# Attention output projection (`o_proj`): operand sums formed on chip from resident tiles, and a new order for its seven Strassen-Winograd products

A Trainium2 kernel in Tile, reviewed for correctness before it was run.

## The reference

~~~python
import jax, jax.numpy as jnp
from jax import lax
import numpy as np
D_MODEL = 1024
BATCH = 1
SEQ = 1024
DEPTH = 2
N_MIXERS = 2
HEAD_DIM = 64
N_Q_HEADS = D_MODEL // HEAD_DIM
N_KV_HEADS = N_Q_HEADS // 4
GROUP = N_Q_HEADS // N_KV_HEADS
Q_DIM = N_Q_HEADS * HEAD_DIM
KV_DIM = N_KV_HEADS * HEAD_DIM
QKV_DIM = Q_DIM + 2 * KV_DIM
WINDOW = 128
BLOCK = 128
ROT_DIM = HEAD_DIM // 4
ROPE_THETA = 500000.0
NEG_INF = -1e30
HGRN_DK = 128
HGRN_HEADS = D_MODEL // HGRN_DK
HGRN_DV = D_MODEL // HGRN_HEADS
CHUNK = 64
D_FF = 4 * D_MODEL
NORM_EPS = 1e-5
N_ATTN_LAYERS = (DEPTH + N_MIXERS - 1) // N_MIXERS
N_HGRN_LAYERS = DEPTH // N_MIXERS
kernel_name = "hybrid_swa_sink_hgrn2_sqrelu"
def rmsnorm(x, gain):
    xf = x.astype(jnp.float32)
    y = xf * lax.rsqrt(jnp.mean(jnp.square(xf), axis=-1, keepdims=True) + NORM_EPS)
    return (y * gain.astype(jnp.float32)).astype(x.dtype)
def rotary_tables(positions):
    inv_freq = ROPE_THETA ** (-jnp.arange(0, ROT_DIM, 2, dtype=jnp.float32) / ROT_DIM)
    ang = positions.astype(jnp.float32)[..., None] * inv_freq
    return jnp.cos(ang), jnp.sin(ang)
def apply_partial_rotary(x, cos, sin):
    half = ROT_DIM // 2
    cos = cos.astype(x.dtype)
    sin = sin.astype(x.dtype)
    x1 = x[..., :half]
    x2 = x[..., half:ROT_DIM]
    return jnp.concatenate([x1 * cos - x2 * sin, x2 * cos + x1 * sin, x[..., ROT_DIM:]], axis=-1)
def sliding_window_attention(h, positions, w_qkv, b_qkv, sinks, w_o):
    bsz, seq, _ = h.shape
    nb = seq // BLOCK
    qkv = h @ w_qkv + b_qkv
    q = qkv[..., :Q_DIM].reshape(bsz, seq, N_KV_HEADS, GROUP, HEAD_DIM)
    k = qkv[..., Q_DIM:Q_DIM + KV_DIM].reshape(bsz, seq, N_KV_HEADS, HEAD_DIM)
    v = qkv[..., Q_DIM + KV_DIM:].reshape(bsz, seq, N_KV_HEADS, HEAD_DIM)
    cos, sin = rotary_tables(positions)
    q = apply_partial_rotary(q, cos[:, :, None, None, :], sin[:, :, None, None, :])
    k = apply_partial_rotary(k, cos[:, :, None, :], sin[:, :, None, :])
    qb = q.reshape(bsz, nb, BLOCK, N_KV_HEADS, GROUP, HEAD_DIM)
    def band(t):
        tp = jnp.pad(t, ((0, 0), (BLOCK, 0), (0, 0), (0, 0)))
        tp = tp.reshape(bsz, nb + 1, BLOCK, N_KV_HEADS, HEAD_DIM)
        return jnp.concatenate([tp[:, :-1], tp[:, 1:]], axis=2)
    kb = band(k)
    vb = band(v)
    scores = jnp.einsum('bnqkgd,bnskd->bnkgqs', qb, kb).astype(jnp.float32) * (HEAD_DIM ** -0.5)
    qi = jnp.arange(BLOCK)[:, None]
    kj = jnp.arange(2 * BLOCK)[None, :]
    delta = qi + BLOCK - kj
    key_pos = jnp.arange(nb)[:, None, None] * BLOCK + kj[None] - BLOCK
    mask = (delta >= 0) & (delta < WINDOW) & (key_pos >= 0)
    scores = jnp.where(mask[None, :, None, None], scores, NEG_INF)
    sink = sinks.astype(jnp.float32).reshape(1, 1, N_KV_HEADS, GROUP, 1, 1)
    m = jnp.maximum(jnp.max(scores, axis=-1, keepdims=True), sink)
    e = jnp.exp(scores - m)
    probs = e / (jnp.sum(e, axis=-1, keepdims=True) + jnp.exp(sink - m))
    out = jnp.einsum('bnkgqs,bnskd->bnqkgd', probs.astype(vb.dtype), vb)
    return out.reshape(bsz, seq, Q_DIM) @ w_o
def hgrn2_recurrence(h, lower_bound, w_in, g_norm, w_o):
    bsz, seq, _ = h.shape
    nc = seq // CHUNK
    q, f, i, g = jnp.split(h @ w_in, 4, axis=-1)
    q = jax.nn.silu(q.astype(jnp.float32))
    lb = lower_bound.astype(jnp.float32)
    forget = lb + (1.0 - lb) * jax.nn.sigmoid(f.astype(jnp.float32))
    k = 1.0 - forget
    log_f = jnp.log(forget)
    def to_chunks(t, d):
        return t.reshape(bsz, nc, CHUNK, HGRN_HEADS, d).transpose(1, 0, 3, 2, 4)
    xs = (to_chunks(q, HGRN_DK), to_chunks(k, HGRN_DK),
          to_chunks(i.astype(jnp.float32), HGRN_DV), to_chunks(log_f, HGRN_DK))
    causal = jnp.tril(jnp.ones((CHUNK, CHUNK), dtype=bool))
    def chunk_step(state, inp):
        qc, kc, vc, lc = inp
        b = jnp.cumsum(lc, axis=2)
        o_inter = jnp.einsum('bhtd,bhde->bhte', qc * jnp.exp(b), state)
        diff = b[:, :, :, None, :] - b[:, :, None, :, :]
        decay = jnp.exp(jnp.where(causal[None, None, :, :, None], diff, -jnp.inf))
        scores = jnp.einsum('bhtd,bhtsd,bhsd->bhts', qc, decay, kc)
        o_intra = jnp.einsum('bhts,bhse->bhte', scores, vc)
        b_last = b[:, :, -1]
        new_state = jnp.exp(b_last)[..., None] * state + jnp.einsum(
            'bhsd,bhse->bhde', kc * jnp.exp(b_last[:, :, None, :] - b), vc)
        return new_state, o_inter + o_intra
    state0 = jnp.zeros((bsz, HGRN_HEADS, HGRN_DK, HGRN_DV), jnp.float32)
    _, o = lax.scan(chunk_step, state0, xs)
    o = o.transpose(1, 0, 3, 2, 4).reshape(bsz, seq, HGRN_HEADS * HGRN_DV)
    o = rmsnorm(o, g_norm) * jax.nn.silu(g.astype(jnp.float32))
    return o.astype(h.dtype) @ w_o
def sqrelu_mlp(h, w_up, w_down):
    return jnp.square(jax.nn.relu(h @ w_up)) @ w_down
def setup_inputs(seed: int = 0) -> dict:
    key = jax.random.key(seed)
    ks = jax.random.split(key, 16)
    f32 = jnp.float32
    def nrm(k, shape, scale):
        return jax.random.normal(k, shape, f32) * scale
    x = jax.random.normal(ks[0], (BATCH, SEQ, D_MODEL), f32)
    positions = jnp.broadcast_to(jnp.arange(SEQ, dtype=jnp.int32)[None, :], (BATCH, SEQ))
    return {
        "x": x,
        "positions": positions,
        "mix_norm": 1.0 + nrm(ks[1], (DEPTH, D_MODEL), 0.02),
        "mlp_norm": 1.0 + nrm(ks[2], (DEPTH, D_MODEL), 0.02),
        "final_norm": 1.0 + nrm(ks[3], (D_MODEL,), 0.02),
        "attn_w_qkv": nrm(ks[4], (N_ATTN_LAYERS, D_MODEL, QKV_DIM), D_MODEL ** -0.5),
        "attn_b_qkv": nrm(ks[5], (N_ATTN_LAYERS, QKV_DIM), 0.02),
        "attn_sinks": nrm(ks[6], (N_ATTN_LAYERS, N_Q_HEADS), 0.5),
        "attn_w_o": nrm(ks[7], (N_ATTN_LAYERS, Q_DIM, D_MODEL), Q_DIM ** -0.5),
        "hgrn_w_in": nrm(ks[8], (N_HGRN_LAYERS, D_MODEL, 4 * D_MODEL), D_MODEL ** -0.5),
        "hgrn_g_norm": 1.0 + nrm(ks[9], (N_HGRN_LAYERS, HGRN_HEADS * HGRN_DV), 0.02),
        "hgrn_w_o": nrm(ks[10], (N_HGRN_LAYERS, HGRN_HEADS * HGRN_DV, D_MODEL), D_MODEL ** -0.5),
        "hgrn_lower_bounds": nrm(ks[11], (DEPTH, HGRN_HEADS * HGRN_DK), 0.1),
        "mlp_w_up": nrm(ks[12], (DEPTH, D_MODEL, D_FF), D_MODEL ** -0.5),
        "mlp_w_down": nrm(ks[13], (DEPTH, D_FF, D_MODEL), D_FF ** -0.5),
    }
def reference(x, positions, mix_norm, mlp_norm, final_norm, attn_w_qkv, attn_b_qkv, attn_sinks,
              attn_w_o, hgrn_w_in, hgrn_g_norm, hgrn_w_o, hgrn_lower_bounds, mlp_w_up, mlp_w_down):
    lbs = jnp.cumsum(jax.nn.softmax(hgrn_lower_bounds.astype(jnp.float32), axis=0), axis=0)
    lbs = lbs - lbs[0:1]
    for layer in range(DEPTH):
        j = layer // N_MIXERS
        h = rmsnorm(x, mix_norm[layer])
        if layer % N_MIXERS == 0:
            y = sliding_window_attention(h, positions, attn_w_qkv[j], attn_b_qkv[j],
                                         attn_sinks[j], attn_w_o[j])
        else:
            y = hgrn2_recurrence(h, lbs[layer], hgrn_w_in[j], hgrn_g_norm[j], hgrn_w_o[j])
        x = x + y.astype(x.dtype)
        h = rmsnorm(x, mlp_norm[layer])
        x = x + sqrelu_mlp(h, mlp_w_up[layer], mlp_w_down[layer]).astype(x.dtype)
    return rmsnorm(x, final_norm)
_drawn_inputs = setup_inputs
def setup_inputs(seed=0):
    import zlib
    import numpy as np
    out = dict(_drawn_inputs(seed))
    spreads = {}
    factors = {'mix_norm': 4.24,
     'final_norm': 8.943,
     'attn_sinks': 37.87,
     'hgrn_g_norm': 22.663,
     'hgrn_lower_bounds': 8.0,
     'mlp_norm': 5.717}
    for name, (base, spread) in spreads.items():
        noise = np.random.default_rng([zlib.crc32(name.encode()), seed]).standard_normal(out[name].shape)
        drawn = base * np.exp(spread * noise) if base else spread * noise
        out[name] = __import__('jax').numpy.asarray(drawn.astype(out[name].dtype))
    for name, factor in factors.items():
        out[name] = (out[name] * factor).astype(out[name].dtype)
    return out
~~~

## The kernel before

This version passed the check below.

Parts that the change does not touch are left out, as marked.

~~~python
import heapq
from contextlib import ExitStack
import numpy as np
import concourse.bass as bass
import concourse.tile as tile
from concourse import mybir
from concourse.masks import make_identity
F32 = mybir.dt.float32
F32R = mybir.dt.float32r
I32 = mybir.dt.int32
AF = mybir.ActivationFunctionType
ALU = mybir.AluOpType
AX = mybir.AxisListType
P = 128
T = 1024
D = 1024
KT = D // P
NH = 2
TH = T // NH
FF = 4096
MT = FF // P
EPS = 1e-5
N_PAR = 6 * KT
NHQ = 16
NG = 4
HD = 64
ROT = 16
NBLK = T // P
BPH = NBLK // NH
NEG = -1e30
INV_FREQ = [float(v) for v in np.float32(500000.0) ** (-np.arange(0, ROT, 2, dtype=np.float32) / np.float32(ROT))]
MAGIC = 12582912.0
TWO_PI = (6.28125, 2029.0 / 2**20, 2 * np.pi - 6.28125 - 2029.0 / 2**20)
PI_DOWN = float(np.float32(3.1415925))
BUFS = {"a": 60, "t": 18, "m": 6, "sm": 8, "wr": 6, "wh": 5, "wl": 5, "p": 4, "q": 4}
CH = 64
QB = 32
LEVELS = 5
NCH = 16
HOMES = "aaaaaaaaaaaa"
K_SPANS = ((-1, 3), (2, 6), (5, 8))
# ... lines 42 to 63 left out
class Buf:
# ... lines 65 to 72 left out
    def conflicts(self, part, writes):
        for k in self.keys(part):
            if k in self.writer:
                yield self.writer[k]
            if writes:
                yield from self.readers.get(k, ())
    def note(self, op, part, writes):
        if not writes:
# ... lines 81 to 87 left out
    def handle(self):
        if self.tile is None:
            tag = f"{self.tag}_{self.slot}"
            self.tile = self.pool.tile(self.shape, self.dtype, tag=tag, name=self.name, bufs=1)
# ... lines 92 to 97 left out
ENGINES = ("SP", "PE", "ACT", "DVE", "Pool")
LATENCY = {
# ... lines 100 to 105 left out
WEIGH = 1.0
DRAIN = {"whole": 200.0, "columns": 200.0}
LOAD, STORE = 4200.0,3200.0
SUM = 6400.0
HALF = {"ACT": 125.0, "DVE": 105.0}
READERS = {"ACT": "DVE", "DVE": "ACT"}
TABLES = {AF.Sqrt: "sqrt", AF.Sin: "sin", AF.Exp: "exp", AF.Tanh: "exp"}
WAIT = 0.5
FIRST = {"SP": 700.0, "PE": 850.0, "ACT": 700.0, "DVE": 800.0, "Pool": 800.0}
TABLE, REUSE, PASSES = 1283.0, 200.0, 4
FULL = {512: 227.3, 256: 119.8}
LEAD = 100
BEHIND = 120
PAIR = slice(0, TH // 2), slice(TH // 2, TH)
WARM = 9
EVACUATE = 100
HK = KT // 2
INNER = 4, 4
FIRSTS = 2, 2
ORDER, AHEAD, HELD = (1, 5, 2, 6, 3, 7, 4), 2, (3, 7, 4)
class Schedule:
# ... lines 127 to 267 left out
    def backward(self, done):
# ... lines 269 to 309 left out
        for bufs in self.tags.values():
            bufs.sort(key=lambda b: min(place[op] for op in b.users))
    def order(self):
        best = None
        for k in range(PASSES):
# ... lines 315 to 324 left out
    def issue(self, lay_out):
        ops = self.order()
        lay_out()
        for op in ops:
            op.ways[op.engine][0]()
class Net:
    def __init__(self, ctx, tc, io):
# ... lines 332 to 335 left out
        self.pool = ctx.enter_context(tc.tile_pool(name="sb", bufs=1))
        self.pp = ctx.enter_context(tc.tile_pool(name="ps", bufs=1, space=bass.MemoryType.PSUM))
        self.dram = ctx.enter_context(tc.tile_pool(name="dr", bufs=1, space=bass.MemoryType.DRAM))
# ... lines 339 to 357 left out
    def tile(self, tag, bufs, shape, dt, pool=None):
        self.n += 1
        return self.s.tile(pool or self.pool, bufs, list(shape), dt, tag, f"{tag}{self.n}")
    def const(self, shape, dt=F32):
        return self.tile(f"c{self.n}", 1, shape, dt)
    def a(self, dt=F32, shape=(P, TH)):
        return self.tile("a", BUFS["a"], shape, dt)
    def t(self, dt=F32, shape=(P, TH), tag="t"):
        return self.tile(tag, BUFS[tag], shape, dt)
    def psum(self, tag="p"):
        return self.tile(tag, BUFS[tag], (P, TH), F32, self.pp)
# ... lines 369 to 374 left out
    def keep(self, v):
        d = self.tile(f"d{self.n}", 1, (P, TH), F32, self.dram)
# ... lines 377 to 432 left out
    def raw(self, src):
        r = self.tile("wr", BUFS["wr"], (P, TH), F32)
        self.dma(r, src, 4 * P * TH)
        return r
    def weight_split(self, z, first=0, engines=("ACT",), parts=False):
        hi, lo = (self.tile(tag, BUFS[tag], (P, TH), F32R) for tag in ("wh", "wl"))
# ... lines 439 to 468 left out
    def sum_squares(self, tiles, n=TH):
# ... lines 470 to 476 left out
        return acc
    def token_rstd(self, acc, inner=1.0, outer=1.0, n=TH, keep=False, more=(), busy=(0, 0)):
        ps = self.psum("q")
        nb = n // P
# ... lines 481 to 496 left out
        self.stt(z, v, -0.5 * outer, z, ALU.mult, ALU.mult, 4)
        if keep:
            y, r = self.const((P, BPH)), y
        else:
# ... lines 501 to 503 left out
    def lay_out(self):
        for v in (self.par, self.ones, self.ident, self.prev_mask, self.mean, self.eps, self.neg, *self.square[:1]):
            v.buf.handle()
        for tag in ("a", "t", "wr", "wh", "wl"):
            for k in range(BUFS[tag]):
                self.pool.tile([P, TH], F32, tag=f"{tag}_{k}", name=f"{tag}_first{k}", bufs=1)
# ... lines 510 to 533 left out
    def square_relu(self, m, hf, c, psum):
# ... lines 535 to 539 left out
        else:
# ... lines 541 to 545 left out
            self.s.add({"ACT": (on_act, 2 * (94 + TH * 0.834) + 150)}, [c], [c])
        self.hid[m, hf] = self.keep(r)
    def gained(self, which, kt, hf):
        u = self.t()
# ... lines 550 to 555 left out
    def begin(self, which):
        self.b, self.u = {k: [] for k in range(1, 8)}, []
        for kt in range(KT):
            u = self.gained(which, kt, 0)
            self.b[1 + kt // HK].append(self.split(u))
            self.u.append(self.keep(u))
            yield
    def finish(self, which, upper_first=False, keep=False):
        x, t, q01, q11 = self.b, [], [], []
        self.u3, self.u5 = [], []
# ... lines 566 to 569 left out
        def lower():
            for j in range(HK):
# ... lines 572 to 574 left out
                x[5].append(self.split(t[j]))
                if keep:
                    self.u5.append(self.keep(t[j]))
        def upper():
            for j in range(HK):
                q11.append(self.gained(which, j + HK, 1))
                x[3].append(self.split(q11[j]))
                if keep:
                    self.u3.append(self.keep(q11[j]))
        for part in (upper, lower) if upper_first else (lower, upper):
            part()
# ... lines 586 to 592 left out
        for j in range(HK):
            z = stored(j + HK)
            self.tt("any", z, z, t[j], ALU.subtract)
            x[4].append(self.split(z))
            if keep:
                self.u4.append(self.keep(z))
        return x
    def mlp_first(self, layer):
        self.layer, self.hid, self.y = layer, {}, {}
        yield from self.begin(2 + layer)
        if not layer:
            self.weigh(0)
    def mlp_second(self):
        self.first = [self.pair_first(m) for m in range(FIRSTS[self.layer])]
        x = self.finish(2 + self.layer, keep=True)
        if not self.layer:
            self.weigh(1)
        return x
    def product(self, ps, w, x, start, n=TH):
        more = {} if start else {"skip_group_check": True}
        for j in range(HK):
            c = slice(j * P, j * P + P)
            self.mm3(ps, (w[0][:, c], w[1][:, c]), x[j], start and j == 0, j == HK - 1, n, **more)
    def strassen_weights(self, first, second, done=(), inner=()):
# ... lines 617 to 622 left out
        self.tt("any", s4, a[0, 1], s2, ALU.subtract)
        order = [(1, a[0, 0]), (5, s1), (2, a[0, 1]), (6, s2), (3, s4), (7, s3), (4, a[1, 1])]
        order = [(name, z) for name, z in order if name not in done]
        own = {2: a[0, 1], 3: s4, 5: s1}
        for leaf, rows, names, places in inner:
            if rows:
                up, low = (z if isinstance(z, View) else own[z] if isinstance(z, int) else self.raw(z) for z in rows)
                upper, lower = self.t(tag="m"), self.t(tag="m")
                L, R = slice(0, 2 * P), slice(2 * P, TH)
# ... lines 632 to 636 left out
            for name, place in zip(names, places):
                order.insert(place, ((leaf, name), self.rows[leaf][name]))
        self.fourth, self.fifth = s4, s1
        w = {name: self.weight_split(z, 2 * P * (isinstance(name, tuple) and name[1] == "4")) for name, z in order}
        self.s.lead = 0
        return w
    def inner_operands(self, own, kept, homes, stream=False):
# ... lines 644 to 648 left out
        L, R = slice(0, 2 * P), slice(2 * P, TH)
# ... lines 650 to 660 left out
        if not homes:
            for name, parts in list(x.items()):
                x[name] = [self.tile(f"d{self.n}", 1, (P, TH), F32, self.dram) for _ in range(2)]
# ... lines 664 to 681 left out
    def inner_products(self, leaf, w, x, sums, steps, fresh=()):
        main, side = (self.psum()[:, : 2 * P] for _ in range(2))
        L, R = slice(0, 2 * P), slice(2 * P, TH)
# ... lines 685 to 708 left out
    def pair_first(self, m):
# ... lines 710 to 713 left out
        main, own, u1 = self.psum("q"), self.psum(), self.t()
        self.product(main, w[0], self.b[1], True)
        self.copy(u1, main)
        self.product(own, w[1], self.b[2], True)
        self.tt("DVE", u1, own, u1, ALU.add)
        self.square_relu(m, 0, u1, False)
        return main
    def pair(self, m, x, leaves):
# ... lines 722 to 751 left out
        if leaves:
            if not begun:
                self.product(main, w[1], x[1], True)
                u1 = read(main)
                self.sums[2].append((m, u1))
# ... lines 757 to 763 left out
        elif not begun:
            own = self.psum()
            self.product(main, w[1], x[1], True)
            u1 = read(main)
            self.product(own, w[2], x[2], True)
            self.tt("DVE", u1, own, u1, ALU.add)
            self.square_relu(m, 0, u1, False)
        between(0)
        if not leaves:
            self.product(side, w[5], x[5], True)
            p5 = read(side)
        elif odd:
# ... lines 776 to 780 left out
        between(1)
        self.product(main, w[6], x[6], False)
        u2 = read(main)
        if leaves:
# ... lines 785 to 789 left out
        else:
            self.product(side, w[3], x[3], False)
            self.tt("DVE", u2, side, u2, ALU.add)
            self.square_relu(m, 1, u2, False)
        between(2)
        if leaves and last:
            u3 = self.t()
            z4 = self.inner_products(4, w, self.quarters[4], [self.sums[4][-1][1], u3], ((1, 2), (6,), (5, 7), (3, 4)))
            next(z4)
        self.product(main, w[7], x[7], False)
        if leaves and last:
            next(z4)
# ... lines 802 to 811 left out
        if not leaves:
            self.product(main, w[4], x[4], False)
            self.square_relu(m + half, 0, main, True)
            return
# ... lines 816 to 833 left out
    def mlp(self, cut):
        x = self.mlp_second()
        for m in range(MT // 2):
# ... lines 837 to 844 left out
            if self.layer and m == 1:
                self.weigh(0)
                self.weigh(1)
        yield from self.down(cut)
    def hidden(self, i, hf, p):
        z = self.t()
# ... lines 851 to 979 left out
    def rope_tables(self):
# ... lines 981 to 1014 left out
        for z in (self.trig[0], self.trig[1], minus):
            d = self.tile(f"d{self.n}", 1, (P, n), F32, self.dram)
# ... lines 1017 to 1031 left out
    def attention_constants(self):
        self.sink = self.const((P, NHQ))
        self.dma(self.sink, self.io["sinks"].partition_broadcast(P), 4 * P * NHQ)
        W = NG * HD
# ... lines 1036 to 1048 left out
        self.dk = self.tile(f"d{self.n}", 1, (2 * NG * HD, T), F32, self.dram)
        self.dq = {(hf, gp): self.tile(f"d{self.n}", 1, (NHQ * HD, TH), F32, self.dram) for hf in range(NH) for gp in range(2)}
# ... lines 1051 to 1110 left out
            if K_SPANS[i][0] < 0:
                for z in self.ks[i]:
                    self.memset(z[:, :P].bitcast(F32).only((-1, 0), (-1, HD)), 0.0, "Pool", late)
                for z in self.kl[i]:
                    self.memset(z[:HD, :P].bitcast(F32).only(-1), 0.0, "Pool", late)
        return self.ks[i], self.kl[i]
    def first_loads(self):
        ahead = []
        self.s.lead = LEAD
        self.x = [[None] * NH for _ in range(KT)]
        self.op("ACT", self.nc.scalar.dma_start, [self.par], [self.io["par"]], 100, self.par, self.io["par"], tail=3000.0)
        for kt in range(KT):
            if kt < BUFS["wr"]:
                c = kt % 2 * TH
                ahead.append(self.raw(self.io["wqkv"][0, kt // 2][:, c : c + TH]))
            x = self.x[kt][0] = self.a()
            if kt:
                self.dma(x, self.io["x"][0, kt], 4 * P * TH)
            else:
                for i, c in enumerate(PAIR):
                    self.dma(x[:, c].only(i), self.io["x"][0, kt][:, c], 4 * P * TH // 2)
        self.s.lead = 0
        return ahead
    def qkv(self, hf, h, r, ahead=()):
        W = NG * HD
        shares, tables = [self.a() for _ in range(2)], None
        for cg in range(3):
            if cg == 0:
                kp, vp = ([self.psum() for _ in range(2)] for _ in range(2))
            else:
                qp = [self.psum() for _ in range(4)]
            for kt in range(KT):
                self.s.lead = LEAD
                c = kt % 2 * TH
                known = cg == 0 and kt < len(ahead)
                raw = ahead[kt] if known else self.raw(self.io["wqkv"][cg, kt // 2][:, c : c + TH])
                start = kt == cg == hf == 0
                w = self.weight_split(raw, engines=("DVE", "ACT") if start else ("ACT",), parts=start)
                self.s.lead = 0
                hh, hl = h[kt]
                first, last = kt == 0, kt == KT - 1
                for b in range(BPH if cg == 0 else 0):
                    tok = slice(b * P, b * P + P)
                    hi = hh[:, tok].only(b // 2) if start else hh[:, tok]
                    self.mm3(vp[b // 2][:, b % 2 * W : b % 2 * W + W], (hi, hl[:, tok]), tuple(z[:, :W].only(0) if start else z[:, :W] for z in w), first and b % 2 == 0,
                             last, W, skip_group_check=True)
                sides = w if cg else [z[:, W:] for z in w]
                for m, ps in enumerate(qp if cg else kp):
                    self.mm3(ps, tuple(z[:, m * P : m * P + P] for z in sides), (hh, hl), first, last)
                yield
            if cg == 0:
                total = self.spread(r)
                for z, scale in zip(shares, (1.0, HD**-0.5)):
                    self.act(z, total, AF.Copy, scale=scale)
                self.keys(hf, kp, shares[0], self.table(hf, True))
                for b in range(BPH):
                    self.value(hf * BPH + b, vp[b // 2][:, b % 2 * W : b % 2 * W + W], r[:, b : b + 1])
                tables = self.table(hf, False)
            else:
                for m, ps in enumerate(qp):
                    self.queries(hf, cg - 1, m, ps, shares[1], tables)
    def value(self, n, ps, r):
        W = NG * HD
        if n % 2 == 0:
            self.v.append(self.a(F32, (P, 2, W)))
        v = self.v[n // 2][:, n % 2].only(n)
        self.stt(v, ps, r, self.bias_v, ALU.mult, ALU.add, W)
        if n % 2 == 0:
            self.dv.append(self.a(F32, (P, 2, W)))
        if n:
            before = self.v[(n - 1) // 2][:, (n - 1) % 2].only(n - 1)
            self.tt("any", self.dv[n // 2][:, n % 2].only(n), v, before, ALU.subtract, W)
    def attend(self, hf, out):
        blocks = range(hf * BPH, hf * BPH + BPH)
        for gp in range(NG // 2):
            stacks = [[self.a(F32R) for _ in range(4)] for _ in range(2)]
            for k, z in enumerate(sum(stacks, [])):
                self.dma(z.bitcast(F32), self.dq[hf, gp][k * P : k * P + P], 4 * P * TH, late=1000.0)
            for e in range(2):
                g = 2 * gp + e
                for j in range(2):
                    out[g, j] = self.a()
                sign = 1.0 if hf == gp else -1.0
                for n in blocks[::4]:
                    parts = []
                    for b in range(n, n + 4):
                        parts.append(self.attend_block(g, b, stacks[e]))
                        yield
                    self.values(g, n, parts, out, sign)
    def values(self, g, n, parts, out, sign):
        both = [y for block in parts for y, v in block]
        po = [self.psum("q").rearrange("p (h s) -> p h s", h=2) for _ in range(2)]
        for b, block in enumerate(parts):
            for k, (y, v) in enumerate(block):
                for rr in range(2):
                    self.mm(po[b // 2][rr * HD : rr * HD + HD, :, b % 2 * P : b % 2 * P + P], v, y[:, 2 * rr : 2 * rr + 2],
                            k == 0, k == len(block) - 1, 2 * P, 2.0, "columns", both)
        for b in range(2):
            for j in range(2):
                self.act(out[g, j][:, b * 2 * P : b * 2 * P + 2 * P].only(n + 2 * b), po[b][:, j], AF.Copy, 2 * P, scale=sign)
    def attend_block(self, g, n, stacks):
        i = (n >= 3) + (n >= 6)
        c = slice((n - 1 - K_SPANS[i][0]) * P, (n + 1 - K_SPANS[i][0]) * P)
        tok = slice((n % BPH) * P, (n % BPH) * P + P)
        ks, kl = self.ks[i][g].only(*((m, k) for m in (n - 1, n) for k in (0, HD))), self.kl[i][g].only(n - 1, n, "o")
        m = self.t(F32, (P, 4, P + 2), "m")
        self.ts("Pool", m[:, :, P : P + 1], self.sink[:, 4 * g : 4 * g + 4].unsqueeze(2), 1.0, None, ALU.mult, None, 4)
        scores = [self.psum("q").rearrange("p (h s) -> p h s", h=2) for _ in range(2)]
        for h in range(4):
            self.mm(scores[h // 2][:, h % 2], stacks[h][:, tok], ks[:, c], h % 2 == 0, False, 2 * P)
        for h in range(4):
            self.mm(scores[h // 2][:, h % 2], stacks[h][:, tok], kl[:, c], False, h % 2 == 1, 2 * P)
        for jj, ps in enumerate(scores):
            mj = m[:, 2 * jj : 2 * jj + 2, :P].only(jj)
            self.copy(mj, ps[:, :, P:], 2 * P)
            prev = ps[:, :, :P] if n else self.neg.unsqueeze(2).to_broadcast([P, 2, P])
            mask = self.prev_mask.unsqueeze(1).to_broadcast([P, 2, P])
            self.op("DVE", self.nc.vector.copy_predicated, [mj], [mask, prev], 70 + 2 * P * 1.04, mj, mask, prev)
        mx, den = self.t(F32, (P, 4), "sm"), self.t(F32, (P, 4), "sm")
        self.op("DVE", self.nc.vector.tensor_reduce, [mx], [m], 610, mx, m[:, :, : P + 1], AX.X, ALU.max, negate=True)
        for j in range(4):
            mj = m[:, j, : P + 1].only(f"e{j}")
            self.act(mj, mj, AF.Exp, P, bias=mx[:, j : j + 1], accum=den[:, j : j + 1].only(j))
        self.op("DVE", self.nc.vector.reciprocal, [den], [den], 100, den, den)
        self.tt("any", m[:, :, :P], m[:, :, :P], den.unsqueeze(2).to_broadcast([P, 4, P]), ALU.mult)
        pt = self.psum("q").rearrange("p (h s) -> p h s", h=4)
        for j in range(4):
            self.transpose(pt[:, j], m[:, j, :P])
        own, v = self.t(F32, (P, 4, P)), self.v[n // 2].only(n)[:, n % 2, g * HD : g * HD + HD]
        mask = self.own_t.unsqueeze(1).to_broadcast([P, 4, P])
        if n:
            y = self.t(F32, (P, 4, P))
            self.copy(y, pt)
            self.tt("any", own, y, mask, ALU.mult)
            parts = [(y, self.v[(n - 1) // 2].only(n - 1)[:, (n - 1) % 2, g * HD : g * HD + HD]),
                     (own, self.dv[n // 2].only(n)[:, n % 2, g * HD : g * HD + HD])]
        else:
            self.tt("DVE", own, pt, mask, ALU.mult)
            parts = [(own, v)]
        return parts
    def proj_weight(self, name, p, kept):
        a = lambda i, k: self.io["wo"][k, p, :, i]
        self.s.lead = LEAD
        if name in (1, 2, 4):
            z = self.raw(a(*{1: (0, 0), 2: (0, 1), 4: (1, 1)}[name]))
        elif name == 7:
            z = self.t(tag="m")
            self.dma_sum(z, a(0, 0), a(1, 0))
        else:
            if name == 5:
                z = kept[p] = self.a()
                self.dma_sum(z, a(1, 0), a(1, 1))
            else:
                z = kept[p]
                self.dma_add(z, a(0, 0) if name == 6 else a(0, 1))
        w = self.weight_split(z)
        self.s.lead = 0
        return w
    def o_proj(self, out, b):
        kept, ready, p1, p5, later, x = {}, {}, [], [], [], {k: [] for k in range(1, 8)}
        order = [(name, p) for name in (1, 2, 5, 6, 3, 7, 4) for p in range(HK)]
        main = [self.psum() for _ in range(HK)]
        b00, n10 = b
        for p in range(HK):
            x[1].append(self.split(b00[p]))
            b00[p] = self.keep(b00[p])
        for p in range(HK):
            x[2].append(self.split(n10[p], sign=-1.0))
            n10[p] = self.keep(n10[p])
        def product(name, bank, start, stop=True):
            more = {} if start else {"skip_group_check": True}
            todo = order.index((name, 0))
            for p in range(HK):
                for q in order[: todo + p + 1 + 1]:
                    if q not in ready:
                        ready[q] = self.proj_weight(*q, kept)
                w = ready[name, p]
                for m in range(HK):
                    c = slice(m * P, m * P + P)
                    self.mm3(bank[m], (w[0][:, c], w[1][:, c]), x[name][p], start and p == 0, p == HK - 1, **more)
                yield
        def residual(m, hf):
            z = self.a()
            self.dma(z, self.io["x"][hf, m], 4 * P * TH)
            return z
        yield from product(1, main, True)
        for m in range(HK):
            z = self.a()
            self.copy(z, main[m])
            p1.append(z)
        yield from product(2, main, False)
        for m in range(HK):
            z = self.x[m][0] = residual(m, 0)
            self.tt("DVE", z, main[m], z, ALU.add)
            self.copy(main[m], p1[m], psum=False)
        n01, n10k = [out[1][0 + p // 2, p % 2] for p in range(HK)], n10
        t, n01k = n01, [self.keep(z) for z in n01]
        for p in range(HK):
            self.dma_add(t[p], b00[p])
            x[5].append(self.split(t[p]))
        yield from product(5, main, False)
        for m in range(HK):
            z = p1[m]
            self.tt("DVE", z, main[m], z, ALU.subtract)
            p5.append(z)
        yield
        b11 = [out[1][2 + p // 2, p % 2] for p in range(HK)]
        for p in range(HK):
            self.dma_add(t[p], b11[p])
            x[6].append(self.split(t[p], sign=-1.0))
            x[3].append(self.split(b11[p]))
        for p in range(HK):
            self.dma_add(t[p], n10k[p])
            x[4].append(self.split(t[p]))
            self.dma_add(b11[p], n01k[p])
            x[7].append(self.split(b11[p]))
        yield from product(6, main, False)
        for m in range(HK):
            z = self.a()
            self.copy(z, main[m])
            self.dma_add(z, self.io["x"][1, m])
            later.append(z)
        side = [self.psum("q") for _ in range(HK)]
        yield from product(3, side, True)
        for m in range(HK):
            self.x[m][1] = later[m]
            self.tt("DVE", later[m], side[m], later[m], ALU.add)
        later = []
        yield from product(7, main, False)
        for m in range(HK):
            z = self.a()
            self.tt("DVE", z, p5[m], main[m], ALU.subtract)
            self.dma_add(z, self.io["x"][0, m + HK])
            later.append(z)
        for m in range(HK):
            z = self.x[m + HK][1] = residual(m + HK, 1)
            self.tt("DVE", z, z, main[m], ALU.subtract)
        yield from product(4, side, True)
        for m in range(HK):
            z = self.x[m + HK][0] = later[m]
            self.tt("DVE", z, z, side[m], ALU.subtract)
        yield
    def attention(self, layer):
        self.v, self.dv, self.ks, self.kl = [], [], [None] * 3, [None] * 3
        out = [{}, {}]
        ahead = self.first_loads()
        h = [self.scaled(layer, 0)]
        self.attention_constants()
        run(self.qkv(0, *h[0], ahead))
        self.load_x([1])
        h.append(self.scaled(layer, 1))
        interleave(self.attend(0, out[0]), self.qkv(1, *h[1]), 16, 24)
        tiles = [[out[0][2 * k + p // 2, p % 2] for p in range(HK)] for k in range(2)]
        proj, first = self.o_proj(out, tiles), self.mlp_first(layer)
        for k, _ in enumerate(self.attend(1, out[1])):
            if k % 4 < 3 or k == 15:
                next(proj)
        for k in range(14):
            next(proj)
            if k % 3 == 2:
                next(first)
        run(proj)
        run(first)
    def hgrn_constants(self):
        bounds = self.const((P, 2 * KT))
        self.dma(bounds, self.io["lb"], 4 * P * 2 * KT)
        l0, l1 = (bounds[:, i * KT : i * KT + KT] for i in range(2))
        top, e0, e1, lb = (self.const((P, KT)) for _ in range(4))
        self.tt("DVE", top, l0, l1, ALU.max, KT)
        for e, l in ((e0, l0), (e1, l1)):
            self.tt("DVE", e, l, top, ALU.subtract, KT)
            self.act(e, e, AF.Exp, KT)
        self.tt("DVE", lb, e0, e1, ALU.add, KT)
        self.op("DVE", self.nc.vector.reciprocal, [lb], [lb], 100, lb, lb)
        self.tt("DVE", e0, e0, lb, ALU.mult, KT)
        self.tt("DVE", e1, e1, lb, ALU.mult, KT)
        self.tt("DVE", lb, e0, e1, ALU.add, KT)
        self.tt("DVE", lb, lb, e0, ALU.subtract, KT)
        self.f_mul, self.f_add = self.const((P, KT)), self.const((P, KT))
        self.ts("DVE", self.f_mul, lb, -0.5, 0.5, ALU.mult, ALU.add, KT)
        self.tt("DVE", self.f_add, self.f_mul, lb, ALU.add, KT)
        nc = self.nc
        si, ti, bits = (self.t(I32, (P, QB)) for _ in range(3))
        self.op("Pool", nc.gpsimd.iota, [si], [], 300, si, pattern=[[0, QB]], base=0, channel_multiplier=1)
        self.op("Pool", nc.gpsimd.iota, [ti], [], 300, ti, pattern=[[1, QB]], base=0, channel_multiplier=0)
        self.ts("DVE", si, si, QB - 1, None, ALU.bitwise_and, None, QB)
        self.tt("DVE", bits, si, ti, ALU.bitwise_xor, QB)
        self.diag = self.const((P, QB))
        self.ts("DVE", self.diag, bits, 0, None, ALU.is_equal, None, QB)
        self.level_mask = []
        for lg in range(LEVELS):
            mask, later = self.const((P, QB), I32), self.t(I32, (P, QB))
            self.ts("DVE", mask, bits, lg, None, ALU.logical_shift_right, None, QB)
            self.ts("DVE", mask, mask, 1, None, ALU.is_equal, None, QB)
            self.ts("DVE", later, ti, 1 << lg, None, ALU.bitwise_and, None, QB)
            self.ts("DVE", later, later, 0, None, ALU.is_gt, None, QB)
            self.tt("DVE", mask, mask, later, ALU.mult, QB)
            self.level_mask.append(mask)
    def put_by(self, views):
        return [self.keep(v.bitcast(F32)) for v in views]
    def take_back(self, kept):
        views = [self.a(F32R) for _ in kept]
        for v, k in zip(views, kept):
            self.dma(v.bitcast(F32), k, 4 * P * TH)
        return views
    def fetched(self, operands):
        return [self.take_back(z) if isinstance(z, list) else z for z in operands]
    def two_first(self, which, e, x):
        self.s.lead = LEAD
        w = [self.weight_split(self.raw(self.io["win"][which[0], e][:, c : c + TH])) for c in (0, TH)]
        self.s.lead = 0
        main, own, y0 = self.psum(), self.psum(), self.t()
        self.product(main, w[0], x[1], True)
        self.copy(y0, main)
        self.product(own, w[1], x[2], True)
        self.tt("DVE", y0, own, y0, ALU.add)
        return main, y0
    def two(self, which, e, x, out, begun=None):
        w = self.strassen_weights(*(self.io["win"][i, e] for i in which), (1, 2) if begun else ())
        main, y0 = begun or (self.psum(), self.t())
        side, own = self.psum(), begun or self.psum()
        y1, z0, z1 = (self.t() for _ in range(3))
        out += [(y0, y1), (z0, z1)]
        if not begun:
            self.product(main, w[1], x[1], True)
            self.copy(y0, main)
        yield
        self.product(side, w[5], self.fetched(x[5]), True)
        self.copy(z1, side)
        yield
        self.product(main, w[6], x[6], False)
        self.copy(y1, main)
        yield
        if not begun:
            self.product(own, w[2], x[2], True)
            self.tt("DVE", y0, own, y0, ALU.add)
        yield
        self.product(main, w[7], x[7], False)
        self.tt("DVE", z1, main, z1, ALU.add)
        yield
        self.product(side, w[3], self.fetched(x[3]), False)
        self.tt("DVE", y1, side, y1, ALU.add)
        yield
        self.product(main, w[4], x[4], False)
        self.copy(z0, main)
        yield
    def pairs(self, z):
        return z.rearrange("p (n a) -> p n a", a=2)
    def fours(self, z):
        return z.rearrange("p (n s) -> p n s", s=4)
    def gates(self, e, x, rs, r, out, begun):
        y = []
        yield from self.two((0, 3), e, x, y, begun[0])
        qs, gs = (list(z) for z in y)
        for hf in range(NH):
            for z in (qs[hf], gs[hf]):
                self.tt("any", z, z, r[hf], ALU.mult)
                u = self.t()
                self.act(u, z, AF.Tanh, scale=0.5)
                if z is gs[hf]:
                    self.stt(z, u, 1.0, z, ALU.add, ALU.mult)
                else:
                    qs[hf] = [self.t() for _ in range(2)]
                    for i, c in enumerate(PAIR):
                        self.stt(self.fours(qs[hf][i])[:, :, 1:3].only("q"), self.pairs(u[:, c]), 1.0, self.pairs(z[:, c]), ALU.add, ALU.mult, TH // 2)
            gs[hf] = self.keep(gs[hf])
        y = []
        yield from self.two((1, 2), e, x, y, begun[1])
        fs, vs = (list(z) for z in y)
        ks = [self.t() for _ in range(NH)]
        for hf in range(NH):
            f, k, v = fs[hf], ks[hf], vs[hf]
            self.tt("any", f, f, r[hf], ALU.mult)
            self.act(f, f, AF.Tanh, scale=0.5)
            self.ts("DVE", f, f, self.f_mul[:, e : e + 1], self.f_add[:, e : e + 1], ALU.mult, ALU.add)
            self.act(k, f, AF.Identity, bias=self.ones[:, :1], scale=-1.0)
            ps = self.psum("q")
            for c in range(BPH):
                self.transpose(ps[:, c * P : c * P + P], v[:, c * P : c * P + P])
            for c in range(BPH):
                self.act(v[:, c * P : c * P + P].only(c), ps[:, c * P : c * P + P], AF.Copy, P, scale=rs[hf][:, c : c + 1])
            vs[hf] = self.keep(v)
        out += zip(qs, fs, ks, gs, vs)
    def recurrence(self, e, gates, totals, out):
        nc = self.nc
        NC = NH * BPH
# ... lines 1497 to 1510 left out
        def merge(lg, part):
            H = 1 << lg
# ... lines 1513 to 1685 left out
    def out_operands(self, e, hf, g, x):
# ... lines 1687 to 1693 left out
        elif e < HK:
            self.tt("any", self.beside, g, self.beside, ALU.subtract)
            put(5, self.beside)
            self.later.append((self.keep(self.beside), self.keep(g)))
        else:
            t, q = (self.back(z) for z in self.later[p])
# ... lines 1700 to 1730 left out
    def hgrn_out(self, x, totals):
        kept, y, r = {}, {}, [self.a() for _ in range(NH)]
        order = [(name, p) for name in ORDER for p in range(HK)]
        ready = {}
        def operand(name, p):
# ... lines 1736 to 1738 left out
        def products(name, bank, start, apart=False):
            todo = order.index((name, 0))
            for p in range(HK):
                for q in order[: todo + p + 1 + AHEAD]:
                    if q not in ready:
                        ready[q] = operand(*q)
# ... lines 1745 to 1787 left out
    def spill(self, hf):
        for kt in range(KT):
            self.x[kt][hf] = self.keep(self.x[kt][hf])
    def hgrn_first(self, layer):
        run(self.begin(layer))
        self.rs = [self.token_rstd(self.sum_squares([self.x[kt][0] for kt in range(KT)]), keep=True)]
        self.spill(0)
    def hgrn(self, layer):
        self.hgrn_constants()
        x, r = self.finish(layer, True), [self.a() for _ in range(NH)]
        begun = [self.two_first(which, 0, x) for which in ((0, 3), (1, 2))]
        self.rs.append(self.token_rstd(self.sum_squares([self.x[kt][1] for kt in range(KT)]), keep=True))
        for y, z in zip(r, self.rs):
            self.copy(y, self.spread(z))
# ... lines 1802 to 1890 left out
def build(arrays, phases):
    import concourse.bacc as bacc
    nc = bacc.Bacc("TRN2", target_bir_lowering=False, num_devices=1)
    io = {
        k: nc.dram_tensor(f"in_{k}", a.shape, mybir.dt.from_np(a.dtype), kind="ExternalInput").ap()
        for k, a in arrays.items()
    }
    io["out"] = nc.dram_tensor("out", (NH, KT, P, TH), F32, kind="ExternalOutput").ap()
# ... lines 1899 to 1912 left out
def kernel(**inputs):
    from concourse.bass_utils import run_bass_kernel_spmd
    arrays = layout({k: np.asarray(v) for k, v in inputs.items()})
    nc = build(arrays, network)
# ... lines 1917 to 1920 left out
~~~

## The change

The output projection multiplies attention output by `wo` as a 2x2 block product with seven block multiplications. The edit stops copying `b00`, `n10` and `n01` to DRAM and forms the sums b00-b01, b00-b01+b11, b00-b01+b11-b10 and b11-b01 directly from the SBUF tiles, using `b00` as the accumulator of the first three and `b11` of the last. It also runs product 3, which needs only `b11` and writes its own `side` banks, ahead of product 6. This should remove twelve tile stores and give the operand of product 6 more time to be ready.

~~~diff
--- before.py
+++ after.py
@@ -1267,17 +1267,15 @@
         self.s.lead = 0
         return w
     def o_proj(self, out, b):
         kept, ready, p1, p5, later, x = {}, {}, [], [], [], {k: [] for k in range(1, 8)}
-        order = [(name, p) for name in (1, 2, 5, 6, 3, 7, 4) for p in range(HK)]
+        order = [(name, p) for name in (1, 2, 5, 3, 6, 7, 4) for p in range(HK)]
         main = [self.psum() for _ in range(HK)]
         b00, n10 = b
         for p in range(HK):
             x[1].append(self.split(b00[p]))
-            b00[p] = self.keep(b00[p])
         for p in range(HK):
             x[2].append(self.split(n10[p], sign=-1.0))
-            n10[p] = self.keep(n10[p])
         def product(name, bank, start, stop=True):
             more = {} if start else {"skip_group_check": True}
             todo = order.index((name, 0))
             for p in range(HK):
@@ -1302,12 +1300,12 @@
         for m in range(HK):
             z = self.x[m][0] = residual(m, 0)
             self.tt("DVE", z, main[m], z, ALU.add)
             self.copy(main[m], p1[m], psum=False)
-        n01, n10k = [out[1][0 + p // 2, p % 2] for p in range(HK)], n10
-        t, n01k = n01, [self.keep(z) for z in n01]
+        n01 = [out[1][p // 2, p % 2] for p in range(HK)]
+        t = b00
         for p in range(HK):
-            self.dma_add(t[p], b00[p])
+            self.dma_add(t[p], n01[p])
             x[5].append(self.split(t[p]))
         yield from product(5, main, False)
         for m in range(HK):
             z = p1[m]
@@ -1319,20 +1317,20 @@
             self.dma_add(t[p], b11[p])
             x[6].append(self.split(t[p], sign=-1.0))
             x[3].append(self.split(b11[p]))
         for p in range(HK):
-            self.dma_add(t[p], n10k[p])
+            self.dma_add(t[p], n10[p])
             x[4].append(self.split(t[p]))
-            self.dma_add(b11[p], n01k[p])
+            self.dma_add(b11[p], n01[p])
             x[7].append(self.split(b11[p]))
+        side = [self.psum("q") for _ in range(HK)]
+        yield from product(3, side, True)
         yield from product(6, main, False)
         for m in range(HK):
             z = self.a()
             self.copy(z, main[m])
             self.dma_add(z, self.io["x"][1, m])
             later.append(z)
-        side = [self.psum("q") for _ in range(HK)]
-        yield from product(3, side, True)
         for m in range(HK):
             self.x[m][1] = later[m]
             self.tt("DVE", later[m], side[m], later[m], ALU.add)
         later = []
~~~

## The check

The check is the build for the chip, then a run in the instruction-level simulator with its race detector on. The run must end, and the outputs must be finite and agree with the reference within bounds. The ways it can end:

A. it passes
B. a data race: two accesses to the same memory (SBUF, PSUM or DRAM) that nothing orders, a PSUM bank conflict among them
C. a semaphore race: a wait that different increments can meet, or an increment or clear that is not ordered with a wait and can change what the wait sees
D. deadlock or hang: instructions wait on each other for ever, whether the build finds the cycle, the simulator stops, or the run times out
E. NaN or inf turns up in an output or on the way
F. wrong values: finite, but they differ from the reference by more than the check allows
G. a read of memory that was never written or still holds another tile's data, or an access out of bounds
H. the build refuses the kernel: no space, an operand or instruction that the hardware rules do not allow, or a check of the builder such as low-precision accumulation
I. the chip stops the program with an error

## The review, before the run

**Activation operands.** `attend` stores `out[0]` as b00 and -b10, and `out[1]` as -b01 and b11, through `sign = 1.0 if hf == gp else -1.0`.
- The new `t = b00; dma_add(t[p], n01[p])` gives b00-b01, as before.
- Adding b11 and then n10 gives the operands of products 6 and 4. `dma_add(b11[p], n01[p])` gives b11-b01 for product 7.
- `n01` and `n10` are only read, so their late use is sound.
- `split` leaves its source intact: the old code stored `b00` and re-used `t` after splitting them.

All seven right-hand operands are unchanged.

**Generator timing.** `attend(1)` yields 16 times, and `proj` is advanced 13 times inside that loop. The ninth advance, at k=10, reads `out[1]` for groups 0 and 1. `values` has already run for both. `b11` is read at the fourteenth advance, after `attend` has ended. Safe.

**Ordering of DMA accumulates.** SBUF-to-SBUF `dma_add` was already used for `dma_add(t[p], b11[p])`. The split of `b00` before the add, and each add before the next split, go through the same recorded conflicts. No new unordered pair is seen.

**PSUM.** Product 3 starts in `side` and product 6 accumulates in `main`, so they share no bank. `side` is held until the add after product 6. The four "q" banks are free of attention work by then. Product 4 re-uses `side` after that add has read it. Accumulation onto the copied `p1` in `main` is unchanged.

**Slots of tag "a".** The b00 and n10 tiles, eight in all, now stay resident longer. A program-order estimate at the start of `proj` is:
- `out[0]` 8, and two split operands 16
- key tiles about 16, values about 6
- stacks 8, `out[1]` 2

That is about 56 of 60, if keys and splits use this tag. It is tight but fits. The allocator is not shown, so some doubt stays.

**Weights: the least trusted place.** The new `order` also drives `proj_weight`, through `for q in order[: todo + p + 1 + 1]`. That function is not stateless. Name 5 creates `z = kept[p]` as a10+a11. Names 6 and 3 then both add in place to the same tile: `self.dma_add(z, a(0, 0) if name == 6 else a(0, 1))`.

In the old order (5, 6, 3), `kept[p]` goes:
- 5: a10+a11
- 6: a10+a11+a00
- 3: a10+a11+a00+a01

The algorithm needs these chained sums: product 6 takes the second, product 3 the third.

In the new order (5, 3, 6) it goes:
- 5: a10+a11
- 3: a10+a11+a01, with a00 missing
- 6: a10+a11+a01+a00, with a01 in excess

The prefetch confirms this. The last step of product 5 takes `order[:13]`, so `(3, 0)` is added to `kept[0]` before any `(6, p)` is touched. The write-after-write dependency keeps exactly this wrong sequence. `proj_weight` is not in the diff.

**Size of the error.** With T2 = b00-b01+b11 and `x[6]` = -T2:
- Product 3 is short by a00·b11, and product 6 gains -a01·T2.
- The upper rows of the second token half take both errors.
- The lower rows of both halves take the error in `main` with the opposite sign.
- Only `self.x[m][0]` for m<4 stays right.

Each spurious term sums 512 channels with weights of spread 1/32, about 0.7 of the rms of its right-hand operand. With `mix_norm` scaled by 4.24, that is as large as the true projection. RMS normalisation and later layers do not cancel it. Everything stays finite, and no read is uninitialised, because `kept[p]` exists from name 5.

**Chances:** A 2%, B 2%, C 1%, D 5%, E 1%, F 85%, G 1%, H 3%, I 0%.

Forecast: F.

## The result

The version gave wrong values.

~~~text
output 0 (1, 1024, 1024): relative error 9.584e-01 (under 2e-2 is asked for); farthest at (0, 962, 731): -5.701450824737549 for 38.367454528808594
~~~

## The repair

A later version passed the same check. Against the failing version:

~~~diff
--- before.py
+++ after.py
@@ -1247,28 +1247,27 @@
         else:
             self.tt("DVE", own, pt, mask, ALU.mult)
             parts = [(own, v)]
         return parts
     def proj_weight(self, name, p, kept):
         a = lambda i, k: self.io["wo"][k, p, :, i]
         self.s.lead = LEAD
         if name in (1, 2, 4):
             z = self.raw(a(*{1: (0, 0), 2: (0, 1), 4: (1, 1)}[name]))
-        elif name == 7:
+        elif name == 5:
+            z = kept[p] = self.a()
+            self.dma_sum(z, a(1, 0), a(1, 1))
+        elif name == 6:
+            z = kept[p]
+            self.dma_add(z, a(0, 0))
+        else:
             z = self.t(tag="m")
-            self.dma_sum(z, a(0, 0), a(1, 0))
-        else:
-            if name == 5:
-                z = kept[p] = self.a()
-                self.dma_sum(z, a(1, 0), a(1, 1))
-            else:
-                z = kept[p]
-                self.dma_add(z, a(0, 0) if name == 6 else a(0, 1))
+            self.dma_sum(z, a(0, 0), a(1, 0), *((a(1, 1), a(0, 1)) if name == 3 else ()))
         w = self.weight_split(z)
         self.s.lead = 0
         return w
     def o_proj(self, out, b):
         kept, ready, p1, p5, later, x = {}, {}, [], [], [], {k: [] for k in range(1, 8)}
         order = [(name, p) for name in (1, 2, 5, 3, 6, 7, 4) for p in range(HK)]
         main = [self.psum() for _ in range(HK)]
         b00, n10 = b
         for p in range(HK):
~~~

## Why

**The fault.** The change moves product 3 ahead of product 6: `order = [(name, p) for name in (1, 2, 5, 3, 6, 7, 4) for p in range(HK)]`. The same list decides when the weights are prepared, through `for q in order[: todo + p + 1 + 1]` and `self.proj_weight(*q, kept)`. The unchanged `proj_weight` builds three weights as running sums in one tile. Name 5 starts it with `self.dma_sum(z, a(1, 0), a(1, 1))`. Names 6 and 3 each take `z = kept[p]` and add one more block in place: `self.dma_add(z, a(0, 0) if name == 6 else a(0, 1))`.

The algorithm needs these operands:
- product 5: a10+a11
- product 6: a10+a11+a00
- product 3: a10+a11+a00+a01

The old order 5, 6, 3 yields exactly these. With order 5, 3, 6, product 3 gets a10+a11+a01 and product 6 gets all four blocks. `(5, 0)` is entry 8 of `order`. At p = 3 of product 5 the slice is `order[:13]`, which ends with `(3, 0)`. So name 3 adds to `kept[0]` before any entry of name 6 is prepared.

**The arithmetic.** The right-hand operands are b00-b01 (5), -(b00-b01+b11) (6) and b11 (3). For the upper rows of the second token half, P1+P5+P6+P3 should reduce to a00·b01 + a01·b11. With the wrong operands it becomes that sum minus a00·b11 minus a01·(b00-b01+b11).

Product 6 stays in `main`, which is later subtracted into the lower rows. Both token halves of the lower rows therefore gain a01·(b00-b01+b11). Only `self.x[m][0]` for the upper rows is right.

A block of 512 channels with weights of spread 1/32 gives a term about 0.7 times the rms of its right-hand operand. That is comparable to the projection itself. An error of order one, finite, fits the reported 9.584e-01. The farthest point, token 962 and feature 731, lies in a damaged quarter. Later layers mix features, so that position proves little.

**The repair.** The cure is in two places.
- The last branch now gives name 3 its own tile, `z = self.t(tag="m")`. It sums all four blocks there: `*((a(1, 1), a(0, 1)) if name == 3 else ())`.
- Only names 5 and 6 still touch `kept[p]`. `elif name == 6:` adds a00 to a10+a11 whether name 3 came before or not.

This cures the values and does not silence the check. The branch for name 5 is the old code moved, and name 7 still sums a00 and a10 in an "m" tile.

The repair leaves `o_proj` as it was. The new product order, `t = b00`, the dropped `keep` calls and the earlier `side` banks therefore passed in the repaired version. They are not faults in themselves. The new order is wrong together with the old `proj_weight`, and passed with the repaired one.

Putting the order back to 5, 6, 3 for both weights and products would also restore the sums (not run).

**Not settled.** The bodies of `dma_sum`, `dma_add` and the scheduler are left out above. That the in-place adds run in the order in which they are recorded is inferred from `Buf.conflicts`. No run isolates how much of the error comes from product 3 and how much from product 6.

## On a chip

The fault would do the same harm on a chip: the program itself asks for the wrong sums, so the output would be finite and wrong with no error raised. This rests on the code, since no timing, race or simulator rule takes part.

## The review in hindsight

The forecast and the cause were both right. The deciding step was to ask what else reads `order`. The review noted that it "also drives `proj_weight`" and that "That function is not stateless". It then wrote out the contents of `kept[p]` for both orders and counted the prefetch slice `order[:13]` to show that name 3 really comes first. The repair changes exactly that function.

The review cleared the activation operands, generator timing, DMA accumulates and PSUM banks. The repaired version keeps those lines and passes. The doubt about "a" slots, "about 56 of 60", depended on parts left out, and the review said so. The failing version ran to its outputs, so no lack of space or deadlock stopped it.

One remark carries no weight: the scaling of `mix_norm` by 4.24 enlarges the spurious terms and the true projection alike, so it does not bear on their ratio. The comparison of 512 channels with the projection's 1024 stands without it. No other flaw is found in the argument.

## What to carry to other kernels

When a change reorders a list of steps, find every consumer of the list and check which of them keeps state from one step to the next. A helper that builds operands by adding in place to a shared tile has an order written into it. Write out the tile's contents after each step for the old and the new order. Recorded dependencies keep the order of such adds but cannot tell that the order is the wrong one, so the result can be, as here, finite wrong values rather than a race report.
